# A change to a kernel

A Trainium2 kernel in raw Bass. Each change is traced through the code before it is run; then its result is given, and at the end why.

## The inputs

From the reference program:

~~~python
D_MODEL = 1024
BATCH = 1
SEQ = 1024
DEPTH = 1
DEC_BATCH = 8
DEC_SEQ = 1
PAST_LEN = 2048
PAGE_SIZE = 128
HEAD_DIM = 64
N_Q_HEADS = 8
N_KV_HEADS = 2
GQA_GROUP = N_Q_HEADS // N_KV_HEADS
WINDOW = 128
ROT_DIM = HEAD_DIM // 4
ROPE_THETA = 500000.0
N_HGRN_HEADS = 8
HGRN_DK = 64
HGRN_DV = 64
HGRN_CHUNK = 64
D_ATTN = N_Q_HEADS * HEAD_DIM
D_KV = N_KV_HEADS * HEAD_DIM
D_HGRN_K = N_HGRN_HEADS * HGRN_DK
D_HGRN = N_HGRN_HEADS * HGRN_DV
D_MIX = D_ATTN + D_HGRN
IN_SPLITS = (D_ATTN, D_KV, D_KV, D_HGRN_K, D_HGRN_K, D_HGRN, D_HGRN)
IN_COLS = sum(IN_SPLITS)
D_FF = 2816
EPS = 1e-6
NEG_INF = -1e30
kernel_name = "hymba_swa_sink_hgrn2_macaron_step"
_drawn_inputs = setup_inputs
def setup_inputs(seed: int = 0) -> dict:
    key = jax.random.key(seed)
    ks = jax.random.split(key, 24)
    f32 = jnp.float32
    def w(k, shape, fan_in):
        return jax.random.normal(k, shape, f32) * fan_in ** -0.5
    def gain(k, shape):
        return 1.0 + 0.05 * jax.random.normal(k, shape, f32)
    win_keep = min(WINDOW, PAST_LEN)
    return {
        "x_prompt": jax.random.normal(ks[0], (BATCH, SEQ, D_MODEL), f32),
        "x_sample": jax.random.normal(ks[1], (DEC_BATCH, DEC_SEQ, D_MODEL), f32),
        "cache_win_k": jax.random.normal(ks[2], (DEPTH, DEC_BATCH, win_keep, N_KV_HEADS, HEAD_DIM), f32),
        "cache_win_v": jax.random.normal(ks[3], (DEPTH, DEC_BATCH, win_keep, N_KV_HEADS, HEAD_DIM), f32),
        "state_hgrn": 0.3 * jax.random.normal(ks[4], (DEPTH, DEC_BATCH, N_HGRN_HEADS, HGRN_DK, HGRN_DV), f32),
        "ffn1_pre_g": gain(ks[5], (DEPTH, D_MODEL)),
        "ffn1_post_g": gain(ks[6], (DEPTH, D_MODEL)),
        "ffn1_w_gu": w(ks[7], (DEPTH, D_MODEL, 2 * D_FF), D_MODEL),
        "ffn1_w_down": w(ks[8], (DEPTH, D_FF, D_MODEL), D_FF),
        "mix_pre_g": gain(ks[9], (DEPTH, D_MODEL)),
        "mix_post_g": gain(ks[10], (DEPTH, D_MODEL)),
        "w_in": w(ks[11], (DEPTH, D_MODEL, IN_COLS), D_MODEL),
        "attn_sinks": 0.5 * jax.random.normal(ks[12], (DEPTH, N_Q_HEADS), f32),
        "hgrn_lb": 0.1 * jax.random.normal(ks[13], (DEPTH + 1, D_HGRN_K), f32),
        "hgrn_out_g": gain(ks[14], (DEPTH, HGRN_DV)),
        "w_out": w(ks[15], (DEPTH, D_MIX, D_MODEL), D_MIX),
        "ffn2_pre_g": gain(ks[16], (DEPTH, D_MODEL)),
        "ffn2_post_g": gain(ks[17], (DEPTH, D_MODEL)),
        "ffn2_w_gu": w(ks[18], (DEPTH, D_MODEL, 2 * D_FF), D_MODEL),
        "ffn2_w_down": w(ks[19], (DEPTH, D_FF, D_MODEL), D_FF),
    }
def setup_inputs(seed=0):
    import zlib
    import numpy as np
    out = dict(_drawn_inputs(seed))
    spreads = {}
    factors = {'attn_sinks': 8.0, 'ffn2_post_g': 3.614}
    for name, (base, spread) in spreads.items():
        noise = np.random.default_rng([zlib.crc32(name.encode()), seed]).standard_normal(out[name].shape)
        drawn = base * np.exp(spread * noise) if base else spread * noise
        out[name] = __import__('jax').numpy.asarray(drawn.astype(out[name].dtype))
    for name, factor in factors.items():
        out[name] = (out[name] * factor).astype(out[name].dtype)
    return out
~~~

## The kernel

This version passes the check below. Parts that the changes do not touch are left out, as marked.

~~~python
from contextlib import ExitStack
import numpy as np
import concourse.bass as bass
from concourse import mybir
F32 = mybir.dt.float32
F32R = mybir.dt.float32r
U32 = mybir.dt.uint32
BF16 = mybir.dt.bfloat16
ALU = mybir.AluOpType
ACT = mybir.ActivationFunctionType
AX_X = mybir.AxisListType.X
P = 128
D_MODEL, D_FF = 1024, 2816
N_PROMPT, N_SAMPLE, PAST_LEN = 1024, 8, 2048
TOK = N_PROMPT + N_SAMPLE
NG = 3
GW = TOK // NG
KT = D_MODEL // P
HT = D_FF // P
HEAD, N_HEADS, N_KV, GQA = 64, 8, 2, 4
WINDOW, ROT, THETA = 128, 16, 500000.0
EPS, NEG = 1e-6, -2.0 ** 100
CH = 128
N_CH = N_PROMPT // CH
TPH = 4
POOL_TILES = 3
IN_TILES = 22
F_MIN = 2.0 ** -32
LEVELS = (8, 16, 32, 64)
SUB = 8
FFN_STEPS = HT // 2
FFN_GRANULES, FFN_UNITS = 6, 4 * NG + NG * KT
G_IN = FFN_STEPS * FFN_GRANULES
G_OUT = G_IN + IN_TILES
OUT_TILES = NG * KT
G_FFN2 = G_OUT + OUT_TILES
U_IN = FFN_STEPS * FFN_UNITS
U_OUT = U_IN + NG * IN_TILES
U_FFN2 = U_OUT + NG * KT
UNIT_CREDIT, EVAC_CREDIT, READY_CREDIT = FFN_UNITS, NG, 3
T_K, T_V, T_Q, T_F, T_G = 0, 1, 2, 6, 18
# ... lines 42 to 44 left out
BODIES, BODY_UNITS = 8, 5
V_GAIN = {"ffn1_pre": 0, "ffn1_post": 8, "mix_pre": 16, "mix_post": 24, "ffn2_pre": 32, "ffn2_post": 40}
V_LB0, V_LB1, V_OUTG, V_SINK, V_SINKP, NV = 48, 52, 56, 57, 65, 66
M_LVL, M_SUB, NM = 0, 512, 640
# ... lines 49 to 61 left out
def build(nc, ins, outs):
    ctx = ExitStack()
    with ctx:
# ... lines 65 to 70 left out
        def put(name, shape, dt, offset=None):
            size = (2 if dt == BF16 else 4) * int(np.prod(shape[1:]))
            if offset is None:
                offset = at[0]
                at[0] += (size + 31) // 32 * 32
            assert offset + size <= end, (name, offset + size - end)
            return nc.alloc_sbuf_tensor_at(name, shape, dt, offset=offset)
# ... lines 78 to 80 left out
        ident = put("ident", [P, P], F32)
        ones = put("ones", [P, P], F32)
# ... lines 83 to 86 left out
        w_hi = [put(f"w_hi{s}", [P, 1024], F32R) for s in range(2)]
        w_lo = [put(f"w_lo{s}", [P, 1024], F32R) for s in range(2)]
        x_at = at[0]
        x_hi = put("x_hi", [P, NG, KT, GW], F32R)
        x_lo = put("x_lo", [P, NG, KT, GW], F32R)
        x_end = zone = at[0]
        y = put("y", [P, NG, KT, GW], F32)
        resid = put("resid", [P, NG, KT, GW], F32)
        h_at = at[0]
        h = put("h", [P, NG, 4, GW], F32R)
        sq_bufs = [put("sq_a", [P, KT, GW], F32), put("sq_b", [P, KT, GW], F32, h_at + 4 * GW * 4)]
# ... lines 98 to 104 left out
        rms_y = put("rms_y", [P, 2, GW], F32, silu_at + (NG + 1) * GW * 4)
        at[0] = zone
        sm = put("sm", [P, 2, GQA * 2 * CH], F32)
# ... lines 108 to 112 left out
        band_b = put("band_b", [P, 2 * CH], BF16)
        A = put("A", [P, N_HEADS, CH], F32)
# ... lines 115 to 121 stand in the diff
        state = put("state", [P, TPH, HEAD], F32)
        g_end = put("g_end", [P, TPH], F32)
        mx = put("mx", [P, 2, GQA], F32)
        nm = put("nm", [P, 2, GQA], F32)
        es = put("es", [P, 2, GQA], F32)
        rsum = put("rsum", [P, 2, GQA], F32)
        rden = put("rden", [P, 2, GQA], F32)
        f_s = put("f_s", [P, TPH, N_SAMPLE], F32)
        kg_s = put("kg_s", [P, TPH, N_SAMPLE], F32)
        hi_s = put("hi_s", [P, TPH, N_SAMPLE], F32)
        v_s = put("v_s", [P, N_SAMPLE], F32)
        Q = put("Q", [P, TPH, TOK], F32)
        HQ = put("HQ", [P, TPH, TOK], F32)
        fk_at = at[0]
        FK = put("FK", [P, 5, TOK], F32)
        KR = put("KR", [P, TOK], F32)
        F, KG, HI, v_raw, HG = (FK[:, 0], FK[:, 3]), (FK[:, 1], FK[:, 4]), FK[:, 2], FK[:, 4], FK[:, 0:4]
# ... lines 139 to 147 left out
        x2_hi, x2_lo = x_at + 4 * 2 * KT * GW, x_at + 4 * (NG + 2) * KT * GW
        state_s = put("state_s", [P, TPH, N_SAMPLE, HEAD], F32, x2_hi)
        k_win_s = put("k_win_s", [P, N_SAMPLE, WINDOW], F32, x2_lo)
        v_win_s = put("v_win_s", [P, N_SAMPLE, P], F32, x2_lo + 4096)
        kv_s = put("kv_s", [P, TPH, N_SAMPLE, HEAD], F32, fk_at + 4 * 4 * TOK)
        s_at = [zone + 4 * (NG + 1) * KT * GW]
        def scratch(name, shape):
            buf = put(name, shape, F32, s_at[0])
            s_at[0] += 4 * int(np.prod(shape[1:]))
# ... lines 157 to 168 stand in the diff
        raw_full = [sem(f"raw_full{s}") for s in range(3)]
# ... lines 170 to 182 stand in the diff
        resid_full = [sem(f"resid_full{g}") for g in range(NG)]
# ... lines 184 to 195 stand in the diff
        def _(sp):
            sp.dma_start(resid[:, 0], ins["x"][0]).then_inc(resid_full[0], 16)
            sp.dma_start(vecs[:], ins["vecs"]).then_inc(S["consts_in"], 16)
            sp.dma_start(ident[:], ins["ident"]).then_inc(S["consts_in"], 16)
# ... lines 200 to 240 left out
            def load_out(k, after=2):
                sp.wait_ge(S["w_ready"], G_OUT + k + after)
                sp.dma_start((o_raw if k % 3 == 2 and k < 2 * KT else raw[k % 3])[:], ins["w_out"][k % KT]).then_inc(raw_full[k % 3], 16)
# ... lines 244 to 250 stand in the diff
            sp.dma_start(o_raw[:], ins["w_out"][2]).then_inc(raw_full[2], 16)
            sp.wait_ge(S["st_done"], BODIES)
# ... lines 253 to 297 left out
        def _(pe):
            pe.sem_inc(S["unit_done"], UNIT_CREDIT)
# ... lines 300 to 426 left out
            def body(i):
# ... lines 428 to 479 left out
                def scores(h):
                    for j in range(2):
                        for n in range(2):
                            mm = nc.tensor.matmul(PS[:, 4 + n, j * w:(j + 1) * w], Q[half(n), 2 * h + j, c * CH:(c + 1) * CH],
# ... lines 484 to 498 stand in the diff
                    if h == 0:
# ... lines 500 to 503 left out
                    for a in range(na):
                        for n in range(2):
                            mm = nc.tensor.matmul(PS[half(n), 6, h * 2 * CH:(h + 1) * 2 * CH], v_tok[:, k0 + a, half(n)], pv[:, n, a],
# ... lines 507 to 576 left out
            def out_units(k0, k1):
                for k in range(k0, k1):
                    g = k // KT
                    pe.wait_ge(S["w_ready"], READY_CREDIT + G_OUT + k + 1)
                    if k % KT == 0:
                        pe.wait_ge(S["cat_lo_a"], g + 1)
                        pe.wait_ge(S["cat_lo_h"], g + 1)
                    if k == 0:
                        pe.wait_ge(S["unit_evac"], EVAC_CREDIT + U_OUT)
                    hi, lo = (o_hi, o_lo) if k % 3 == 2 and k < 2 * KT else (w_hi[k % 3], w_lo[k % 3])
                    unit(k % 3, U_OUT + k, [((hi[:, j * P:(j + 1) * P], lo[:, j * P:(j + 1) * P]),
                                             (x_hi[:, g, j, :], x_lo[:, g, j, :])) for j in range(KT)])
# ... lines 589 to 595 stand in the diff
                                              start=True, stop=True)
                mm.then_inc(S["s_scored"], 1)
            def sample_outputs():
                pe.wait_ge(S["qf_done"], 1)
                pe.wait_ge(S["smp_in"], 48)
                nc.tensor.matmul(PS[:, 7, 0:TPH * N_SAMPLE], head_ones[:], qk_s[:].rearrange("p t b -> p (t b)"), start=True, stop=True)
                for t in range(TPH):
                    for b in range(N_SAMPLE):
                        for o in range(2):
                            at_ = t * N_SAMPLE + b
                            mm = nc.tensor.matmul(PS[half(o), 6, at_:at_ + 1], state_s[half(o), t, b, :], qf[half(o), t, b:b + 1],
                                                  start=True, stop=True)
                mm.then_inc(S["s_o_done"], 1)
# ... lines 609 to 615 stand in the diff
                                              hv_s[0:N_SAMPLE, :].rearrange("b (t o v) -> b o t v", o=2, v=HEAD)[:, o],
                                              start=True, stop=True)
                mm.then_inc(S["kvp_done"], 1)
            def sample_attend():
                pe.wait_ge(S["pTs_done"], 1)
                pe.wait_ge(S["vrow_in"], 16)
                for b in range(N_SAMPLE):
                    for n in range(2):
                        at_ = n * N_SAMPLE + b
# ... lines 625 to 632 left out
            for j in range(TPH):
                tr = nc.tensor.transpose(PS[0:N_SAMPLE, 5, j * P:(j + 1) * P], hi_s[:, j, :], ident[:])
            tr.then_inc(S["s_turned"], 1)
            out_units(1, 2)
# ... lines 637 to 677 stand in the diff
        @block.gpsimd
        def _(pool):
            nc.gpsimd.memset(ones[:], 1.0).then_inc(S["ones_done"], 1)
# ... lines 681 to 692 left out
                def fold(g):
                    n = ("S", b + 1, g)
                    q = sq_bufs[sq_no[n]]
                    pool.wait_ge(S["sq_done"], norm_no[n] + 1)
                    nc.gpsimd.tensor_tensor(q[:, 0:KT // 2], q[:, 0:KT // 2], q[:, KT // 2:], ALU.add).then_inc(S["sq_folded"], 1)
# ... lines 698 to 738 left out
                nc.gpsimd.tensor_tensor(dd[:, 6], dd[:, 6], batch(KG[t % 2], b), ALU.mult).then_inc(S["kd_done"], 1)
# ... lines 740 to 742 left out
            for i in range(BODIES):
                body(i)
            def low_attention(g):
# ... lines 746 to 761 stand in the diff
            nc.gpsimd.tensor_tensor(state_s[:].rearrange("p t b v -> p (t b) v"), state_s[:].rearrange("p t b v -> p (t b) v"),
                                    f_s[:].rearrange("p t b -> p (t b)").unsqueeze(2).broadcast_to([P, TPH * N_SAMPLE, HEAD]),
                                    ALU.mult).then_inc(S["sdec_done"], 1)
            pool.wait_ge(S["kv_done"], 1)
# ... lines 766 to 781 stand in the diff
                    gain(o % 3, (30 if o == 2 else 41) + 2 * i + o // 3, V_GAIN["ffn2_pre"])
        @block.scalar
        def _(act):
# ... lines 785 to 809 left out
                def square_y(g):
                    act.wait_ge(S["unit_evac"], EVAC_CREDIT + y_evac[g])
                    square(("F", b, g), y[:, g])
# ... lines 813 to 818 left out
                def square_x(g):
                    square(("S", b + 1, g), resid[:, g])
# ... lines 821 to 957 left out
            def hi_attention(g):
                act.wait_ge(S["attc_done"], BODIES if g else BODIES - 1)
                nc.scalar.activation(x_hi[:, g, 0:TPH], gs(Q, g), ACT.Copy).then_inc(S["cat_hi_a"], 1)
            def hi_hgrn(g):
                act.wait_ge(S["ch_done"], g + 1)
                nc.scalar.activation(x_hi[:, g, TPH:], gs(HQ, g), ACT.Copy).then_inc(S["cat_hi_h"], 1)
            def silu_gates(g):
                nc.scalar.activation(gs(HG, g), gs(HG, g), ACT.Silu).then_inc(S["cg_done"], 1)
            def body(i):
# ... lines 967 to 972 left out
                def exponentials(h):
                    act.wait_ge(S["es_ready"], 2 * i + h + 1)
                    if i:
                        act.wait_ge(S["pt_done"], 2 * i + h - 1)
                    nc.scalar.activation(es[:, h, :], es[:, h, :], ACT.Exp).then_inc(S["es_done"], 1)
                    for q in range(GQA):
# ... lines 979 to 991 stand in the diff
                        act.wait_ge(S["att_done"], 2 * i + h)
                    nc.scalar.activation(pT[:, 0:4 * w].rearrange("p (n c) -> p n c", n=2), PS[:, 4:6, 0:2 * w],
                                         ACT.Copy).then_inc(S["ptc_done"], 1)
# ... lines 995 to 1019 left out
                nc.scalar.activation(g_end[:], gb[:, :, CH - 1], ACT.Exp).then_inc(S["gend_done"], 1)
                exponentials(0)
# ... lines 1022 to 1028 stand in the diff
                    head_log(0, 2, TPH, 6)
                    head_exp(0, 2)
                act.wait_ge(S["kdt_done"], i + 1)
                nc.scalar.activation(kdT[:], PS[:, 7, :], ACT.Copy).then_inc(S["kdtc_done"], 1)
# ... lines 1033 to 1050 stand in the diff
                act.wait_ge(S["o_done"], i + 1)
                nc.scalar.activation(batch(HQ[:, t], b), PS[:, 7, :].rearrange("p (j c) -> p j c", j=TPH),
                                     ACT.Copy).then_inc(S["oc_done"], 1)
# ... lines 1054 to 1059 left out
            ST = slice(N_PROMPT, TOK)
            def out_split(k):
                dst, src = (o_hi, o_raw) if k % 3 == 2 and k < 2 * KT else (w_hi[k % 3], raw[k % 3])
                use = (33, 33, 22)[k % 3] + k // 3
                act.wait_ge(raw_full[k % 3], 16 * use + 16)
                act.wait_ge(S["unit_done"], UNIT_CREDIT + U_OUT + k - 2)
                nc.scalar.activation(dst[:], src[:], ACT.Copy).then_inc(S["w_hi_done"], 1)
# ... lines 1067 to 1078 stand in the diff
            out_split(2)
            head_squares(1)
            act.wait_ge(S["s_turned"], 1)
# ... lines 1082 to 1085 left out
            hi_attention(1)
            act.wait_ge(S["css_done"], 3)
# ... lines 1088 to 1095 stand in the diff
            head_squares(2)
            act.wait_ge(S["s_max"], 1)
            nc.scalar.activation(st_s[0:64, 3:4], st_s[0:64, 3:4], ACT.Exp).then_inc(S["s_exp"], 1)
# ... lines 1099 to 1106 left out
            nc.scalar.activation(pT_s[:], PS[:, 3, 0:64], ACT.Copy).then_inc(S["pTs_done"], 1)
            out_split(10)
# ... lines 1109 to 1148 stand in the diff
        @block.vector
        def _(dve):
            seq = Seq(dve, S["dve_seq"])
            dve.sem_inc(S["unit_evac"], EVAC_CREDIT)
            dve.sem_inc(S["w_ready"], READY_CREDIT)
# ... lines 1154 to 1158 left out
            def split_lo(n, s):
                dve.wait_ge(S["w_hi_done"], n + 1)
                nc.vector.tensor_tensor(w_lo[s][:], raw[s][:], w_hi[s][:].bitcast(F32), ALU.subtract)\
                    .then_inc(S["w_ready"], 1)
            def fold(n):
                q = sq_bufs[sq_no[n]]
                dve.wait_ge(S["sq_done"], norm_no[n] + 1)
                nc.vector.tensor_tensor(q[:, 0:KT // 2], q[:, 0:KT // 2], q[:, KT // 2:], ALU.add).then_inc(S["y_folded"], 1)
# ... lines 1167 to 1169 left out
                nc.vector.tensor_tensor(y[:, g], y[:, g], rb, ALU.mult).then_inc(S["y_scaled"], 1)
# ... lines 1171 to 1207 left out
                            nc.vector.tensor_tensor(silu_g[:, g], PS[:, v % 3, :GW], rms[:, g], ALU.mult).then_inc(S["unit_evac"], 1)
# ... lines 1209 to 1211 left out
                            nc.vector.tensor_tensor(prod[:, g], PS[:, v % 3, :GW], rms[:, g], ALU.mult).then_inc(S["unit_evac"], 1)
# ... lines 1213 to 1258 left out
                        nc.vector.tensor_tensor(y[:, g, m, :], y[:, g, m, :], PS[:, d % 3, :GW], ALU.add).then_inc(S["unit_evac"], 1)
# ... lines 1260 to 1384 left out
            def head_scaled(g):
                dve.wait_ge(S["crms_done"], g + 1)
                nc.vector.tensor_tensor(gs(HQ, g), gs(HQ, g), c_root[:], ALU.mult).then_inc(S["co_done"], 1)
            def head_gated(g):
                dve.wait_ge(S["co_done"], g + 1)
                dve.wait_ge(S["cg_done"], g + 1)
                nc.vector.scalar_tensor_tensor(gs(HQ, g), gs(HQ, g), vecs[:, V_OUTG:V_OUTG + 1], gs(HG, g),
                                               ALU.mult, ALU.mult).then_inc(S["ch_done"], 1)
            def low_hgrn(g):
                dve.wait_ge(S["cat_hi_h"], g + 1)
                nc.vector.tensor_tensor(x_lo[:, g, TPH:], gs(HQ, g), x_hi[:, g, TPH:].bitcast(F32),
                                        ALU.subtract).then_inc(S["cat_lo_h"], 1)
            def body(i):
# ... lines 1398 to 1440 left out
                def sub_max(h):
# ... lines 1442 to 1446 left out
                    seq(nc.vector.scalar_tensor_tensor(per(mx), per(mx), HEAD ** -0.5, sinks, ALU.mult, ALU.max))
                    seq(nc.vector.tensor_scalar(nm[:, h, :], mx[:, h, :], -1.0, None, ALU.mult))
                    nc.vector.tensor_tensor(per(es), sinks, per(mx), ALU.subtract).then_inc(S["es_ready"], 1)
# ... lines 1450 to 1456 stand in the diff
                    if i:
                        dve.wait_ge(S["o_done"], i)
                    dve.wait_ge(S["gend_done"], i + 1)
# ... lines 1460 to 1502 left out
                over(1)
# ... lines 1504 to 1514 stand in the diff
                    level(i + 1, 2)
# ... lines 1516 to 1520 left out
            ST = slice(N_PROMPT, TOK)
            def out_split(k):
                hi, lo, src = (o_hi, o_lo, o_raw) if k % 3 == 2 and k < 2 * KT else (w_hi[k % 3], w_lo[k % 3], raw[k % 3])
                dve.wait_ge(S["w_hi_done"], G_OUT + k + 1)
                nc.vector.tensor_tensor(lo[:], src[:], hi[:].bitcast(F32), ALU.subtract).then_inc(S["w_ready"], 1)
            def out_evac(k):
                dve.wait_ge(S["unit_done"], UNIT_CREDIT + U_OUT + k + 1)
                nc.vector.tensor_copy(y[:, k // KT, k % KT, :], PS[:, k % 3, :GW]).then_inc(S["unit_evac"], 1)
            def scaled(g):
                dve.wait_ge(S["rms_done"], norm_no[("F", 1, g)] + 1)
                rb = rms_y[:, g % 2, :].unsqueeze(1).broadcast_to([P, KT, GW])
                nc.vector.tensor_tensor(y[:, g], y[:, g], rb, ALU.mult).then_inc(S["y_scaled"], 1)
            def added(g):
                dve.wait_ge(S["y_scaled"], NG + g + 1)
                dve.wait_ge(resid_full[g], 32)
                for m in range(KT):
                    st = nc.vector.scalar_tensor_tensor(resid[:, g, m, :], y[:, g, m, :], GAIN_F[1][:, m:m + 1],
# ... lines 1538 to 1547 stand in the diff
            nc.vector.tensor_tensor(qk_s[:], HQ[:, :, ST], kg_s[:], ALU.mult).then_inc(S["qf_done"], 1)
            dve.wait_ge(S["att_done"], 2 * BODIES)
            dve.wait_ge(S["win_out"], 32)
            nc.vector.tensor_copy(pick[0:N_SAMPLE], ident[0:N_SAMPLE, 0:N_SAMPLE].unsqueeze(2).broadcast_to([N_SAMPLE, N_SAMPLE, HEAD]))\
# ... lines 1552 to 1643 stand in the diff
    s, t = np.arange(CH)[:, None], np.arange(CH)[None]
    mixc = np.zeros((P, NM), np.float32)
    for i, b in enumerate(LEVELS):
# ... lines 1647 to 1666 left out
def kernel(**inputs):
# ... lines 1668 to 1671 left out
    arrays = {"x": c(x.reshape(NG, GW, KT, P).transpose(0, 3, 2, 1))}
# ... lines 1673 to 1683 left out
    q, k, v, hq, hf, hi, hg = np.split(w_in, np.cumsum([512, 128, 128, 512, 512, 512])[:6], axis=1)
# ... lines 1685 to 1687 left out
    arrays["w_in"] = c(w_in.reshape(KT, P, IN_TILES, P).transpose(2, 1, 0, 3)).reshape(IN_TILES, P, KT * P)
    w_out = inputs["w_out"][0]
    w_att = w_out[:512].reshape(N_KV, GQA, HEAD, D_MODEL).transpose(1, 0, 2, 3).reshape(512, D_MODEL)
# ... lines 1691 to 1697 stand in the diff
    arrays.update(tables())
    nc = bacc.Bacc("TRN2", target_bir_lowering=False, num_devices=1)
    ins = {k: nc.dram_tensor("in_" + k, v.shape, F32, kind="ExternalInput").ap() for k, v in arrays.items()}
# ... lines 1701 to 1711 left out
    sp = r["out_state"].reshape(2, HEAD, TPH, HEAD).transpose(2, 0, 1, 3).reshape(1, 1, N_HEADS, HEAD, HEAD)
# ... lines 1713 to 1717 left out
~~~

## The check

Each version is built for the chip and then run in the instruction-level simulator with its race detector on. The run must end, and the outputs must be finite and agree with the reference within bounds. A version can fail by a data race, a semaphore race, a deadlock, NaN or inf, wrong values, a read of memory that it has not written, or a refusal by the build. The simulator fills memory that was never written with NaN and refuses most reads of bytes that still belong to an earlier tile.

## Change 1, to the kernel above

~~~diff
--- before.py
+++ after.py
@@ -115,7 +115,6 @@
         v_at = at[0]
         V = put("V", [P, N_CH, P], F32)
         kdT = put("kdT", [P, TPH * CH], F32)
-        diag = put("diag", [P, GQA, CH], F32)
         v_tok = put("v_tok", [P, N_CH, P], F32)
         St = put("St", [P, 2 * TPH, HEAD], F32)
         state_at = at[0]
@@ -157,12 +156,12 @@
             assert s_at[0] <= state_at
             return buf
         hv_s = scratch("hv_s", [P, N_HEADS * HEAD])
-        pick = scratch("pick", [P, N_SAMPLE, HEAD])
         v_row = scratch("v_row", [P, P])
         sT = scratch("sT", [P, 2 * N_SAMPLE * GQA])
         pT_s = scratch("pT_s", [P, 2 * N_SAMPLE * GQA])
         p_s = scratch("p_s", [P, WINDOW])
         st_s = scratch("st_s", [P, 6])
+        pick = put("pick", [P, N_SAMPLE, HEAD], F32, zone + 4 * KT * GW)
         qf = put("qf", [P, TPH, N_SAMPLE], F32, x2_hi + 8192)
         qk_s = put("qk_s", [P, TPH, N_SAMPLE], F32, x2_hi + 8192 + 128)
         PS = ctx.enter_context(nc.psum_tensor("PS", [P, 8, 512], F32))
@@ -170,13 +169,13 @@
         for n in ("consts_in w_gained w_hi_done w_ready unit_done unit_evac x_split_lo x_split_hi x_new y_scaled "
                   "sq_done ss_done sq_folded y_folded root_done rms_done spilled gain_done ones_done y_zero silu_done "
                   "h_ready mixc_in rope_in smp_in out_in win_out sig_done fmax_done ln_done rot_done rot_read roped vtp_done "
-                  "vtok_done scan_done vt_done vc_done gend_done a_done kd_done diag_done "
+                  "vtok_done scan_done vt_done vc_done gend_done a_done kd_done divided "
                   "band_done dif0 dif1 dif2 dif3 dif4 dif5 dec0 dec1 dec2 dec3 dec4 dec5 dec6 dec7 qk0 qk1 qk2 qk3 qk4 qk7 "
                   "lvl0 lvl1 lvl2 lvl3 lvl4 "
                   "kdt_done kdtc_done o_done oc_done s_done st_done mem_zero sc_done es_ready es_done "
                   "exp_done rd_done pt_done ptc_done att_done attc_done csq_done css_done croot_done "
                   "crms_done co_done cg_done ch_done cat_hi_a cat_hi_h cat_lo_a cat_lo_h x_split_lo_late "
-                  "s_turned vrow_done hv_done vrow_in qf_done pick_done kcol_done s_scored s_o_done sT_done hqs_done sT_turned s_max s_exp "
+                  "s_turned vrow_done hv_done vrow_in qf_done pick_done kcol_done y2_sq y2_folded y2_scaled x2_half x2_hi x2_low s_scored s_o_done sT_done hqs_done sT_turned s_max s_exp "
                   "s_prob sP_turned pTs_done s_att_done s_attc_done kvp_done kv_done sdec_done snew_done half_in "
                   "h_hi_done h_lo_done dve_seq cleared").split():
             sem(n)
@@ -184,12 +183,12 @@
         S = sems
         norms = [("S", 0, g) for g in range(NG)]
         norms += [("F", 0, g) for g in range(NG)] + [("S", 1, g) for g in range(NG)]
-        norms += [("F", 1, 0), ("F", 1, 1), ("S", 2, 0), ("S", 2, 1), ("F", 1, 2), ("S", 2, 2)]
+        norms += [("F", 1, 0), ("S", 2, 0), ("F", 1, 1), ("S", 2, 1), ("F", 1, 2), ("S", 2, 2)]
         norms += [("F", 2, g) for g in range(NG)]
         norm_no = {n: i for i, n in enumerate(norms)}
         sq_no = {n: 1 if n in (("F", 0, 2), ("S", 0, 1), ("S", 1, 1), ("S", 2, 0), ("S", 2, 1), ("S", 2, 2), ("F", 2, 2)) else 0 for n in norms}
         fold_no = {n: k for k, n in enumerate(n for n in norms if n[0] == "S")}
-        y_fold_no = {n: k for k, n in enumerate(n for n in norms if n[0] == "F" and (n[1] == 1 or n[2] == 0))}
+        y_fold_no = {n: k for k, n in enumerate(n for n in norms if n[0] == "F" and (n[2] == 0 or n == ("F", 1, 1)))}
         GAIN_F = {0: half_gain[:, 0, :], 1: vecs[:, V_GAIN["mix_post"]:V_GAIN["mix_post"] + 8], 2: half_gain[:, 1, :]}
         block = ctx.enter_context(nc.Block())
         @block.sync
@@ -244,7 +243,7 @@
             load_out(3, 1)
             sp.wait_ge(S["unit_done"], UNIT_CREDIT + U_OUT)
             sp.dma_start(state_s[:], ins["state"]).then_inc(S["smp_in"], 16)
-            sp.dma_start(k_win_s[:, :, 0:WINDOW - 1], ins["k_cache"]).then_inc(S["smp_in"], 16)
+            sp.dma_start(k_win_s[:], ins["k_cache"]).then_inc(S["smp_in"], 16)
             sp.dma_start(v_win_s[0:WINDOW - 1], ins["v_cache"]).then_inc(S["smp_in"], 16)
             load_out(4, 1)
             sp.wait_ge(S["o_done"], BODIES)
@@ -484,15 +483,14 @@
                                                   KR[half(n), k0 * CH:(c + 1) * CH], start=False, stop=True, skip_group_check=True)
                     mm.then_inc(S["sc_done"], 1)
                 def probs_by_key(h):
-                    pe.wait_ge(S["diag_done"], 2 * i + h + 1)
+                    pe.wait_ge(S["divided"], 2 * i + h + 1)
                     pe.wait_ge(S["exp_done"], 2 * i + 2)
                     if h:
                         pe.wait_ge(S["ptc_done"], 2 * i + 1)
                     for q in range(GQA):
                         for a in range(na):
                             at_ = (q % 2) * w + a * CH
-                            mm = nc.tensor.matmul(PS[:, 4 + q // 2, at_:at_ + CH], sm[:, h, q * w + a * CH:q * w + (a + 1) * CH],
-                                                  diag[:, q, :], start=True, stop=True)
+                            mm = nc.tensor.transpose(PS[:, 4 + q // 2, at_:at_ + CH], sm[:, h, q * w + a * CH:q * w + (a + 1) * CH], ident[:])
                     mm.then_inc(S["pt_done"], 1)
                 def attend(h):
                     pe.wait_ge(S["ptc_done"], 2 * i + h + 1)
@@ -589,7 +587,6 @@
             half = lambda o: slice(HEAD * o, HEAD * (o + 1))
             def sample_scores():
                 pe.wait_ge(S["kcol_done"], 1)
-                pe.wait_ge(S["croot_done"], 3)
                 for b in range(N_SAMPLE):
                     for n in range(2):
                         mm = nc.tensor.matmul(PS[:, 4 + n, b * GQA:(b + 1) * GQA], k_win_s[half(n), b, :], Q[half(n), :, N_PROMPT + b],
@@ -609,7 +606,6 @@
             def sample_values():
                 pe.wait_ge(S["hv_done"], 1)
                 pe.wait_ge(S["pick_done"], 1)
-                pe.wait_ge(S["croot_done"], 4)
                 for b in range(N_SAMPLE):
                     for o in range(2):
                         mm = nc.tensor.matmul(PS[half(o), 4 + b // 2, 256 * (b % 2):256 * (b % 2) + 256], pick[0:N_SAMPLE, b, :],
@@ -637,41 +633,70 @@
             pe.wait_ge(S["vrow_done"], 1)
             pe.wait_ge(S["hv_done"], 1)
             head_sums(1, 0, TPH, 4)
-            out_units(2, 5)
+            out_units(2, 3)
+            pe.wait_ge(S["croot_done"], 3)
+            sample_values()
+            out_units(3, 4)
+            pe.wait_ge(S["kv_done"], 1)
+            sample_outputs()
             sample_scores()
-            sample_outputs()
-            out_units(5, 6)
+            out_units(4, 5)
             pe.wait_ge(S["sT_done"], 1)
             nc.tensor.transpose(PS[0:W, 4, 0:WINDOW], sT[:], ident[:])\
                 .then_inc(S["sT_turned"], 1)
-            out_units(6, 7)
+            out_units(5, 6)
             pe.wait_ge(S["hqs_done"], 1)
             pe.wait_ge(S["s_exp"], 2)
             head_sums(2, 0, TPH, 4)
-            out_units(7, 8)
+            out_units(6, 7)
             pe.wait_ge(S["s_prob"], 1)
             nc.tensor.transpose(PS[:, 3, 0:W], p_s[0:W, :], ident[0:W, 0:W]).then_inc(S["sP_turned"], 1)
-            out_units(8, 9)
+            out_units(7, 8)
             sample_attend()
-            sample_values()
-            out_units(9, 14)
-            pe.wait_ge(S["kv_done"], 1)
+            out_units(8, 12)
+            pe.wait_ge(S["s_attc_done"], 1)
             norm_sum(("F", 1, 0))
-            out_units(14, 18)
+            out_units(12, 17)
+            norm_sum(("S", 2, 0))
+            out_units(17, 18)
             norm_sum(("F", 1, 1))
-            out_units(18, 20)
-            norm_sum(("S", 2, 0))
-            out_units(20, OUT_TILES)
+            out_units(18, 23)
             norm_sum(("S", 2, 1))
-            def x_ready(g):
-                pe.wait_ge(S["x_split_lo"], NG * 2 + g + 1)
-                pe.wait_ge(S["x_split_lo_late"], NG * 2 + g + 1)
-            def by_then(g):
+            out_units(23, OUT_TILES)
+            def last_sum(part):
+                i = norm_no[("F", 1, 2)]
+                pe.wait_ge(S["y2_folded"], part + 1)
+                if part == 0:
+                    pe.wait_ge(S["root_done"], i - 1)
+                for m in range(2):
+                    mm = nc.tensor.matmul(PS[:, 3 + i % 2, :GW], ones[:], sq_bufs[sq_no[("F", 1, 2)]][:, KT // 2 * part + m, :],
+                                          start=(part == 0 and m == 0), stop=(part == 1 and m == 1))
+                if part:
+                    mm.then_inc(S["ss_done"], 1)
+            def pair_unit(g, o, halves=False):
                 if g == 0:
-                    norm_sum(("F", 1, 2))
-                elif g == 2:
-                    norm_sum(("S", 2, 2))
-            pair_by_group(G_FFN2, U_FFN2, x_ready, by_then)
+                    pe.wait_ge(S["w_ready"], READY_CREDIT + G_FFN2 + o + 1)
+                bank = (2 * g + o) % 3
+                pe.wait_ge(S["unit_evac"], U_FFN2 + 2 * g + o + 1)
+                for k in range(KT):
+                    if halves and k % (KT // 2) == 0:
+                        pe.wait_ge(S["x2_low"], 2 * k // KT + 1)
+                    wh, wl, vh, vl = w_hi[o][:, k * P:(k + 1) * P], w_lo[o][:, k * P:(k + 1) * P], x_hi[:, g, k, :], x_lo[:, g, k, :]
+                    nc.tensor.matmul(PS[:, bank, :GW], wh, vh, start=(k == 0), stop=False)
+                    nc.tensor.matmul(PS[:, bank, :GW], wh, vl, start=False, stop=False)
+                    mm = nc.tensor.matmul(PS[:, bank, :GW], wl, vh, start=False, stop=(k == KT - 1))
+                mm.then_inc(S["unit_done"], 1)
+            last_sum(0)
+            pe.wait_ge(S["x_split_lo_late"], NG * 2 + 1)
+            pair_unit(0, 0)
+            last_sum(1)
+            pair_unit(0, 1)
+            pe.wait_ge(S["x_split_lo_late"], NG * 2 + 2)
+            pair_unit(1, 0)
+            pair_unit(1, 1)
+            pair_unit(2, 0, halves=True)
+            norm_sum(("S", 2, 2))
+            pair_unit(2, 1)
             ffn(G_FFN2, U_FFN2, 1, 2)
             for g in range(1, NG):
                 norm_sum(("F", 2, g))
@@ -746,16 +771,6 @@
                 pool.wait_ge(S["cat_hi_a"], g + 1)
                 nc.gpsimd.tensor_tensor(x_lo[:, g, 0:TPH], Q[:, :, g * GW:(g + 1) * GW],
                                         x_hi[:, g, 0:TPH].bitcast(F32), ALU.subtract).then_inc(S["cat_lo_a"], 1)
-            def border_low(g):
-                pool.wait_ge(S["x_split_hi"], NG * 2 + g + 1)
-                t = slice(0, POOL_TILES)
-                nc.gpsimd.tensor_tensor(x_lo[:, g, t], resid[:, g, t], x_hi[:, g, t].bitcast(F32), ALU.subtract)\
-                    .then_inc(S["x_split_lo"], 1)
-            def border_fold(g):
-                n = ("S", 2, g)
-                q = sq_bufs[sq_no[n]]
-                pool.wait_ge(S["sq_done"], norm_no[n] + 1)
-                nc.gpsimd.tensor_tensor(q[:, 0:KT // 2], q[:, 0:KT // 2], q[:, KT // 2:], ALU.add).then_inc(S["sq_folded"], 1)
             low_attention(0)
             low_attention(1)
             pool.wait_ge(S["s_o_done"], 1)
@@ -766,16 +781,11 @@
             pool.wait_ge(S["sdec_done"], 1)
             nc.gpsimd.tensor_tensor(state_s[:], state_s[:], kv_s[:], ALU.add).then_inc(S["snew_done"], 1)
             low_attention(2)
-            border_low(0)
-            border_fold(0)
             gain(0, 41, V_GAIN["ffn2_pre"])
-            border_low(1)
             gain(1, 41, V_GAIN["ffn2_pre"])
-            border_fold(1)
             gain(2, 30, V_GAIN["ffn2_pre"])
             gain(0, 42, V_GAIN["ffn2_pre"])
-            border_low(2)
-            border_fold(2)
+            pool.wait_ge(S["x_new"], 2 * NG)
             nc.gpsimd.memset(y[:], 0.0).then_inc(S["y_zero"], 1)
             with pool.Fori(1, FFN_STEPS) as i:
                 for o in range(4):
@@ -979,13 +989,12 @@
                         last = nc.scalar.activation(sm[:, h, q * w:(q + 1) * w], PS[:, 4 + q // 2, (q % 2) * w:(q % 2 + 1) * w], ACT.Exp,
                                                     bias=nm[:, h, q:q + 1], scale=HEAD ** -0.5, accum_out=rsum[:, h, q:q + 1])
                     last.then_inc(S["exp_done"], 1)
-                def reciprocals(h):
+                def divide(h):
                     act.wait_ge(S["rd_done"], 2 * i + h + 1)
-                    if 2 * i + h:
-                        act.wait_ge(S["pt_done"], 2 * i + h)
                     for q in range(GQA):
-                        last = nc.scalar.activation(diag[:, q, :], ident[:], ACT.Copy, scale=rden[:, h, q:q + 1])
-                    last.then_inc(S["diag_done"], 1)
+                        part = sm[:, h, q * w:(q + 1) * w]
+                        last = nc.scalar.activation(part, part, ACT.Copy, scale=rden[:, h, q:q + 1])
+                    last.then_inc(S["divided"], 1)
                 def probs(h):
                     act.wait_ge(S["pt_done"], 2 * i + h + 1)
                     if 2 * i + h:
@@ -1022,7 +1031,7 @@
                 unit_end(0)
                 if b and t < TPH - 1:
                     logs(t + 1)
-                reciprocals(0)
+                divide(0)
                 unit_end(1)
                 if i == BODIES - 1:
                     act.wait_ge(S["css_done"], 2)
@@ -1033,18 +1042,19 @@
                 exponentials(1)
                 unit_end(2)
                 if i == BODIES - 1:
-                    act.wait_ge(S["unit_done"], UNIT_CREDIT + U_OUT - 2)
-                    hi_attention(0)
+                    act.wait_ge(S["unit_evac"], EVAC_CREDIT + U_OUT - 2)
+                    silu_gates(0)
                 probs(0)
                 if i < BODIES - 1:
                     first_decays(i + 1)
-                reciprocals(1)
+                divide(1)
                 if i < BODIES - 1:
                     decay(i + 1, 1)
+                if i == BODIES - 1:
+                    hi_attention(0)
                 unit_end(3)
                 if i == BODIES - 1:
-                    act.wait_ge(S["unit_evac"], EVAC_CREDIT + U_OUT)
-                    silu_gates(0)
+                    hi_hgrn(0)
                 probs(1)
                 if i < BODIES - 1:
                     decay(i + 1, 2)
@@ -1067,12 +1077,19 @@
             def square_y(g):
                 act.wait_ge(S["unit_evac"], EVAC_CREDIT + U_OUT + KT * (g + 1))
                 square(("F", 1, g), y[:, g])
+            half_of = lambda a: slice(KT // 2 * a, KT // 2 * (a + 1))
+            def square_last(a):
+                n = ("F", 1, 2)
+                act.wait_ge(S["unit_evac"], EVAC_CREDIT + U_OUT + 2 * KT + KT // 2 * (a + 1))
+                act.wait_ge(S["ss_done"], norm_no[("F", 1, 1)] + 1)
+                nc.scalar.activation(sq_bufs[sq_no[n]][:, half_of(a)], y[:, 2, half_of(a)], ACT.Square, scale=D_MODEL ** -0.5)\
+                    .then_inc(S["sq_done" if a else "y2_sq"], 1)
             def border_hi(g):
                 act.wait_ge(S["x_new"], NG + g + 1)
                 nc.scalar.activation(x_hi[:, g], resid[:, g], ACT.Copy).then_inc(S["x_split_hi"], 1)
             def square_x(g):
                 square(("S", 2, g), resid[:, g])
-            hi_hgrn(0)
+            act.wait_ge(S["unit_evac"], EVAC_CREDIT + U_OUT)
             silu_gates(1)
             silu_gates(2)
             act.preload_act_table_set("natural_log_exp_and_others")
@@ -1088,8 +1105,8 @@
             head_log(1, 0, TPH, 4)
             head_exp(1, 3)
             out_split(4)
+            out_split(5)
             hi_hgrn(1)
-            out_split(5)
             out_split(6)
             out_split(7)
             act.wait_ge(S["hqs_done"], 1)
@@ -1109,40 +1126,46 @@
             act.wait_ge(S["s_att_done"], 1)
             nc.scalar.activation(Q[:, :, ST], PS[:, 3, 0:TPH * N_SAMPLE].rearrange("p (t b) -> p t b", t=TPH),
                                  ACT.Copy).then_inc(S["s_attc_done"], 1)
-            out_split(11)
-            out_split(12)
             act.wait_ge(S["out_in"], 64)
             act.wait_ge(S["s_attc_done"], 1)
             hi_attention(2)
-            out_split(13)
+            out_split(11)
             hi_hgrn(2)
-            out_split(14)
+            out_split(12)
             act.wait_ge(S["cat_lo_h"], NG)
             square_y(0)
+            out_split(13)
+            out_split(14)
+            inverse(("F", 1, 0))
             out_split(15)
             out_split(16)
-            inverse(("F", 1, 0))
+            border_hi(0)
             out_split(17)
+            square_x(0)
             out_split(18)
             square_y(1)
             out_split(19)
-            border_hi(0)
+            inverse(("S", 2, 0))
             out_split(20)
-            square_x(0)
             inverse(("F", 1, 1))
             out_split(21)
+            square_last(0)
             out_split(22)
-            inverse(("S", 2, 0))
+            border_hi(1)
             out_split(23)
-            border_hi(1)
+            square_x(1)
             split_hi(0, 67, 41, U_OUT + 22)
-            square_x(1)
             split_hi(1, 68, 41, U_OUT + 23)
-            square_y(2)
             inverse(("S", 2, 1))
+            square_last(1)
             split_hi(2, 69, 30, U_OUT + 24)
             inverse(("F", 1, 2))
-            border_hi(2)
+            for a in range(2):
+                if a:
+                    act.wait_ge(S["x_new"], 2 * NG)
+                else:
+                    act.wait_ge(S["x2_half"], 1)
+                nc.scalar.activation(x_hi[:, 2, half_of(a)], resid[:, 2, half_of(a)], ACT.Copy).then_inc(S["x2_hi"], 1)
             square_x(2)
             inverse(("S", 2, 2))
             ffn(U_FFN2, 1, [41, 41, 30], 66, 2, lambda: None)
@@ -1450,7 +1473,7 @@
                 def over(h):
                     dve.wait_ge(S["exp_done"], 2 * i + h + 1)
                     if i:
-                        dve.wait_ge(S["diag_done"], 2 * i + h - 1)
+                        dve.wait_ge(S["divided"], 2 * i + h - 1)
                     seq(nc.vector.tensor_tensor(rsum[:, h, :], rsum[:, h, :], es[:, h, :], ALU.add))
                     nc.vector.reciprocal(rden[:, h, :], rsum[:, h, :]).then_inc(S["rd_done"], 1)
                 def states():
@@ -1504,11 +1527,11 @@
                 weights_low(2)
                 if not after:
                     head_scaled(0)
+                    head_gated(0)
                 unit_end(3)
                 states()
                 if not after:
                     weights_low(3)
-                    head_gated(0)
                     return
                 if after:
                     decayed(i + 1, 0)
@@ -1538,10 +1561,38 @@
                                                         resid[:, g, m, :], ALU.mult, ALU.add)
                 st.then_inc(S["x_new"], 1)
             def border_low(g):
-                t = slice(POOL_TILES, KT)
                 dve.wait_ge(S["x_split_hi"], NG * 2 + g + 1)
-                nc.vector.tensor_tensor(x_lo[:, g, t], resid[:, g, t], x_hi[:, g, t].bitcast(F32), ALU.subtract)\
+                nc.vector.tensor_tensor(x_lo[:, g], resid[:, g], x_hi[:, g].bitcast(F32), ALU.subtract)\
                     .then_inc(S["x_split_lo_late"], 1)
+            def border_fold(g):
+                n = ("S", 2, g)
+                q = sq_bufs[sq_no[n]]
+                dve.wait_ge(S["sq_done"], norm_no[n] + 1)
+                nc.vector.tensor_tensor(q[:, 0:KT // 2], q[:, 0:KT // 2], q[:, KT // 2:], ALU.add).then_inc(S["sq_folded"], 1)
+            half_of = lambda a: slice(KT // 2 * a, KT // 2 * (a + 1))
+            def last_fold(a):
+                q = sq_bufs[sq_no[("F", 1, 2)]]
+                if a:
+                    dve.wait_ge(S["sq_done"], norm_no[("F", 1, 2)] + 1)
+                else:
+                    dve.wait_ge(S["y2_sq"], 1)
+                lo, hi = KT // 2 * a, KT // 2 * a + 2
+                nc.vector.tensor_tensor(q[:, lo:hi], q[:, lo:hi], q[:, hi:hi + 2], ALU.add).then_inc(S["y2_folded"], 1)
+            def last_new(a):
+                t = half_of(a)
+                dve.wait_ge(S["rms_done"], norm_no[("F", 1, 2)] + 1)
+                rb = rms_y[:, 0, :].unsqueeze(1).broadcast_to([P, KT // 2, GW])
+                nc.vector.tensor_tensor(y[:, 2, t], y[:, 2, t], rb, ALU.mult).then_inc(S["y2_scaled"], 1)
+                dve.wait_ge(S["y2_scaled"], a + 1)
+                dve.wait_ge(resid_full[2], 32)
+                for m in range(t.start, t.stop):
+                    st = nc.vector.scalar_tensor_tensor(resid[:, 2, m, :], y[:, 2, m, :], GAIN_F[1][:, m:m + 1],
+                                                        resid[:, 2, m, :], ALU.mult, ALU.add)
+                st.then_inc(S["x_new" if a else "x2_half"], 1)
+            def last_low(a):
+                t = half_of(a)
+                dve.wait_ge(S["x2_hi"], a + 1)
+                nc.vector.tensor_tensor(x_lo[:, 2, t], resid[:, 2, t], x_hi[:, 2, t].bitcast(F32), ALU.subtract).then_inc(S["x2_low"], 1)
             low_hgrn(0)
             out_split(2)
             nc.vector.tensor_tensor(qf[:], HQ[:, :, ST], f_s[:], ALU.mult)
@@ -1552,92 +1603,103 @@
                 .then_inc(S["pick_done"], 1)
             out_evac(0)
             out_split(3)
-            head_scaled(1)
             out_evac(1)
             out_split(4)
+            head_scaled(1)
+            out_evac(2)
+            dve.wait_ge(S["smp_in"], 48)
+            nc.vector.tensor_copy(k_win_s[:, :, WINDOW - 1], KR[:, ST]).then_inc(S["kcol_done"], 1)
+            out_split(5)
             head_gated(1)
-            out_evac(2)
-            out_split(5)
-            low_hgrn(1)
+            dve.wait_ge(S["kvp_done"], 1)
+            dve.wait_ge(S["kcol_done"], 1)
+            for t in range(TPH):
+                src = PS[:, 4:8, :].rearrange("p a (b t v) -> p t (a b) v", b=2, t=TPH)[:, t]
+                kvp = nc.vector.tensor_tensor(kv_s[:, t], src, kg_s[:, t, :].unsqueeze(2).broadcast_to([P, N_SAMPLE, HEAD]), ALU.mult)
+            kvp.then_inc(S["kv_done"], 1)
             out_evac(3)
             out_split(6)
-            dve.wait_ge(S["smp_in"], 48)
-            nc.vector.tensor_copy(k_win_s[:, :, WINDOW - 1], KR[:, ST]).then_inc(S["kcol_done"], 1)
-            out_evac(4)
-            out_split(7)
+            low_hgrn(1)
+            dve.wait_ge(S["s_o_done"], 1)
+            small = lambda bank: PS[:, bank, 0:TPH * N_SAMPLE].rearrange("p (t b) -> p t b", t=TPH)
+            seq(nc.vector.tensor_tensor(qk_s[:], hi_s[:], small(7), ALU.mult))
+            nc.vector.tensor_tensor(HQ[:, :, ST], qk_s[:], small(6), ALU.add).then_inc(S["hqs_done"], 1)
             dve.wait_ge(S["s_scored"], 1)
             for n in range(2):
                 turn = nc.vector.tensor_copy(sT[:, 32 * n:32 * n + 32], PS[:, 4 + n, 0:32])
             turn.then_inc(S["sT_done"], 1)
-            dve.wait_ge(S["s_o_done"], 1)
-            small = lambda bank: PS[:, bank, 0:TPH * N_SAMPLE].rearrange("p (t b) -> p t b", t=TPH)
-            seq(nc.vector.tensor_tensor(qk_s[:], hi_s[:], small(7), ALU.mult))
-            nc.vector.tensor_tensor(HQ[:, :, ST], qk_s[:], small(6), ALU.add).then_inc(S["hqs_done"], 1)
-            out_evac(5)
+            out_evac(4)
+            out_split(7)
             dve.wait_ge(S["sT_turned"], 1)
             sink = vecs[0:64, V_SINKP:V_SINKP + 1]
             seq(nc.vector.tensor_reduce(st_s[0:64, 0:1], PS[0:64, 4, 0:WINDOW], AX_X, ALU.max))
             seq(nc.vector.scalar_tensor_tensor(st_s[0:64, 1:2], st_s[0:64, 0:1], HEAD ** -0.5, sink, ALU.mult, ALU.max))
             seq(nc.vector.tensor_scalar(st_s[0:64, 2:3], st_s[0:64, 1:2], -1.0, None, ALU.mult))
             nc.vector.tensor_tensor(st_s[0:64, 3:4], sink, st_s[0:64, 1:2], ALU.subtract).then_inc(S["s_max"], 1)
+            out_evac(5)
             out_split(8)
-            out_evac(6)
             dve.wait_ge(S["s_exp"], 2)
             seq(nc.vector.tensor_tensor(st_s[0:64, 4:5], st_s[0:64, 4:5], st_s[0:64, 3:4], ALU.add))
             seq(nc.vector.reciprocal(st_s[0:64, 5:6], st_s[0:64, 4:5]))
             nc.vector.tensor_scalar(p_s[0:64], p_s[0:64], st_s[0:64, 5:6], None, ALU.mult).then_inc(S["s_prob"], 1)
+            out_evac(6)
             out_split(9)
+            head_scaled(2)
             out_evac(7)
-            head_scaled(2)
             out_split(10)
+            head_gated(2)
             out_evac(8)
-            head_gated(2)
             out_split(11)
-            dve.wait_ge(S["kvp_done"], 1)
-            for t in range(TPH):
-                src = PS[:, 4:8, :].rearrange("p a (b t v) -> p t (a b) v", b=2, t=TPH)[:, t]
-                kvp = nc.vector.tensor_tensor(kv_s[:, t], src, kg_s[:, t, :].unsqueeze(2).broadcast_to([P, N_SAMPLE, HEAD]), ALU.mult)
-            kvp.then_inc(S["kv_done"], 1)
             out_evac(9)
+            low_hgrn(2)
             out_split(12)
             out_evac(10)
             out_split(13)
+            fold(("F", 1, 0))
             out_evac(11)
             out_split(14)
-            low_hgrn(2)
             out_evac(12)
+            scaled(0)
             out_split(15)
-            fold(("F", 1, 0))
             out_evac(13)
+            added(0)
             out_split(16)
             out_evac(14)
             out_split(17)
-            scaled(0)
+            border_low(0)
             out_evac(15)
             out_split(18)
-            added(0)
+            border_fold(0)
             out_evac(16)
             out_split(19)
             fold(("F", 1, 1))
             out_evac(17)
             out_split(20)
-            border_low(0)
             out_evac(18)
+            scaled(1)
             out_split(21)
-            scaled(1)
             out_evac(19)
+            added(1)
             out_split(22)
-            added(1)
             out_evac(20)
+            last_fold(0)
             out_split(23)
             out_evac(21)
             border_low(1)
+            split_lo(G_FFN2, 0)
             out_evac(22)
-            split_lo(G_FFN2, 0)
+            border_fold(1)
+            split_lo(G_FFN2 + 1, 1)
             out_evac(23)
-            split_lo(G_FFN2 + 1, 1)
-            fold(("F", 1, 2))
-            ffn(G_FFN2, U_FFN2, 1, 2, lambda: None, {(0, 1): lambda: scaled(2), (1, 0): lambda: added(2), (1, 1): lambda: border_low(2)})
+            last_fold(1)
+            def last_halves():
+                last_new(0)
+                last_new(1)
+            def last_lows():
+                last_low(0)
+                last_low(1)
+                border_fold(2)
+            ffn(G_FFN2, U_FFN2, 1, 2, lambda: None, {(0, 0): last_halves, (0, 1): last_lows})
 def tables():
     ident = np.eye(P, dtype=np.float32)
     head_ones = np.kron(np.eye(2), np.ones((HEAD, HEAD))).astype(np.float32)
@@ -1691,7 +1753,8 @@
     w_out = np.concatenate([w_att, w_out[512:]], axis=0)
     arrays["w_out"] = c(w_out.reshape(KT, P, KT, P).transpose(2, 1, 0, 3)).reshape(KT, P, KT * P)
     kc, vc = inputs["cache_win_k"][0], inputs["cache_win_v"][0]
-    arrays["k_cache"] = c(kc[:, 1:].reshape(N_SAMPLE, WINDOW - 1, P).transpose(2, 0, 1))
+    arrays["k_cache"] = np.zeros((P, N_SAMPLE, WINDOW), np.float32)
+    arrays["k_cache"][:, :, :WINDOW - 1] = kc[:, 1:].reshape(N_SAMPLE, WINDOW - 1, P).transpose(2, 0, 1)
     arrays["v_cache"] = c(vc[:, 1:].reshape(N_SAMPLE, WINDOW - 1, P).transpose(1, 0, 2))
     arrays["state"] = c(inputs["state_hgrn"][0].reshape(N_SAMPLE, TPH, 2, HEAD, HEAD)
                         .transpose(2, 3, 1, 0, 4)).reshape(P, TPH, N_SAMPLE, HEAD)
~~~

### Trace

1. Hunks in order.
- `diag` (2048 B) leaves; `pick` moves from scratch to `zone + 4 * KT * GW`.
- `diag_done` leaves; `divided` and six `y2_`/`x2_` semaphores arrive.
- `norms` is reordered, and `y_fold_no` loses `("F", 1, 2)`.
- `k_win_s` is loaded whole; the host pads with zeros.
- `probs_by_key` transposes `sm` into banks 4 and 5.
- PE sample work moves, and `sample_values` runs before scores and outputs.
- The last group's norm and FFN2 border split into halves (`last_sum`, `pair_unit`).
- Pool loses `border_low` and `border_fold`, and waits `x_new` before clearing `y`.
- ACT gets `divide`, `square_last`, an earlier `silu_gates(0)` and `hi_hgrn(0)`.
- DVE takes the whole border and a new out-projection order.

2. Does scratch still fit below `state_at`? Removing `diag` lowers `state_at` by 2048 B. `pick` is 8·64·4 = 2048 B and leaves scratch. The balance is unchanged.

3. `pick` covers zone+11008 to 13056, which is the start of `y[:, 1]`. `out_evac(8)` is the first out-projection write there. DVE waits `kvp_done` before `out_evac(3)`, so `sample_values` has read `pick`. The body buffer formerly at those bytes has left-out neighbours; DVE writes `pick` only after `att_done` 16 and `win_out` 32.

4. Softmax division. `divide(h)` waits `rd_done` 2i+h+1, which follows `exp_done` through `over`, so the in-place scale sees finished `sm` and `rsum`. PE waits `divided` 2i+h+1. In body 1, `over(0)` waits `divided` 1, the earlier use of `rden[0]`. `exponentials(0)` waits `pt_done` 1 before rewriting `sm[0]`; in body 7 the values are 13 and 13. The transpose is F32 in and F32 out to PSUM, which the Trainium skill allows, transposes keeping the input dtype. No accumulation is involved.

5. Could `hi_hgrn(0)` inside body 7 deadlock or race? ACT runs `silu_gates(0)`, then `divide(1)`, `hi_attention(0)`, `unit_end(3)`, `hi_hgrn(0)`. DVE runs `over(1)` before `head_scaled(0)` and `head_gated(0)`, and both precede its `unit_end(3)`. U_OUT = 396 + 66 = 462; the wait for evacuation U_OUT−2 covers unit 459, the last of group 0, so `x_hi[:, 0]` is free and its gates are evacuated.

6. `sample_values` writes banks 4 to 7. Banks 4 to 7 held `head_sums(1,...)`: `croot_done` 3 follows its reading. Banks 5 and 7 had held the turned rows before that: `vrow_done` and `hv_done` are waited. ACT passed `attc_done` in `hi_attention(1)` before `head_log(1)`. Next, PE waits `kv_done` before outputs (6, 7) and scores (4, 5), so DVE's read is over.

7. `kv_s` lies on `FK[:, 4]` and `KR`: 4·8·64·4 = 8192 B against 8256 B. The early write ends at 8192 B, short of `KR[:, ST]`, which is the last 32 B; `win_out` 32 precedes it. `k_win_s` is loaded in full, and `smp_in` 48 orders all three loads before its last column is written.

8. Cycle test of the out-projection. DVE reaches `kvp_done` after `out_split(5)`; PE needs `out_units(2,3)` and `croot_done` 3, which ACT supplies before `out_split(4)`. DVE `out_split(6)` needs ACT `hi_hgrn(1)`, which needs `head_gated(1)`, earlier on DVE. `hqs` and `sT` need PE work placed before unit 4. `low_hgrn(2)` follows `out_evac(9)`, while ACT's `out_split(12)` waits only through unit 9. `added(0)` precedes DVE split 16; ACT has issued split 16 before `border_hi(0)`. No cycle closes.

9. Norm indices are F10 = 9, S20 = 10, F11 = 11, S21 = 12, F12 = 13, S22 = 14. The ACT increments of `sq_done` run in that order, with `square_last(1)` giving `sq_done` 14. `square_last(0)` waits `ss_done` 12 before reusing buffer 0. `last_sum(0)` writes bank 4 and waits `root_done` 12, so F11's value there is consumed. S21 uses bank 3. Part 1 accumulates in bank 4 with no start, and the intervening unit uses bank 0. `y_fold_no` gives F00, F10, F11, F20 = 0 to 3, matching four folds.

10. `pair_unit`: U_FFN2 = 486, divisible by 3. Unit v waits evacuation v+1, hence v−3 is evacuated given credit 3. Group 0 waits `x_split_lo_late` 7, group 1 waits 8, group 2 waits `x2_low` 1 and 2. `last_halves` needs F12's root; `last_sum(1)` is issued after only one pair unit, so no evacuation held by the callback is needed.

11. The pool's clear of `y` waits `x_new` 6, incremented by the final half of `last_new`; both halves' reads are earlier on DVE.

12. Remaining counts: `y_scaled` now ends group 2 at 5 rather than 6. A later FFN2 wait on an absolute value would hang; that wait is in left-out lines, so it is not settled. `square_x(0)` also moves ahead of unit 16, so its order against pool's `low_attention(2)` reading `Q` depends on hidden offsets and loads.

13. The printed waits close the moved samples, the halves and the softmax. The riskiest new access is `kv_s` over `KR`, closed by `att_done` 16 and `win_out` 32. The main open hazard is a hang over the shortened `y_scaled` count; the second is a race on a square buffer. On the printed lines the forecast is a pass, with moderate confidence.

Verdict before the run: it passes the check (chance of passing: 57 in 100).

### Result

The version deadlocked.

~~~text
DeadlockException: Deadlock detected!
simulate(): machine quiescent with 6 timeline(s) still parked — deadlock:
  Core 0: DVE waits for an instruction of its own.
  The program has branches, so an instruction said to be still to come may never run.
  Core 0: DVE is stuck at I-10872 (EventSemaphore, just before kernel.py:1198): y_scaled (Sem112) is 6 and must be >= 7. DVE I-10882 (TensorTensor, kernel.py:1193) would add 1, but comes 9 instructions after this wait, on the same engine; 1 more instruction would add to it.
  Core 0: PL is stuck at I-10919 (EventSemaphore): barrier_Pool_Activation_PE_DVE_SP_gather (Sem96) is 1 and must be >= 4. SP I-10916 (Drain, just after kernel.py:207) would add 1, but comes 5 instructions after I-428, where SP is stuck; 2 more instructions would add to it.
  Core 0: PE is stuck at I-10913 (EventSemaphore, just after kernel.py:338): barrier_Pool_Activation_PE_DVE_SP_release (Sem97) is 0 and must be >= 1. PL I-10920 (EventSemaphore) would add 4, but comes 1 instruction after I-10919, where PL is stuck.
  Core 0: SP is stuck at I-428 (DMACopy, kernel.py:207): x_new (Sem111) is 6 and must be >= 7. DVE I-10880 (TensorScalarPtr, kernel.py:1198) would add 1, but comes 8 instructions after I-10872, where DVE is stuck; 2 more instructions would add to it.
  Core 0: ACT is stuck at I-8668 (Activation, kernel.py:818): x_new (Sem111) is 6 and must be >= 7. DVE I-10880 (TensorScalarPtr, kernel.py:1198) would add 1, but comes 8 instructions after I-10872, where DVE is stuck; 2 more instructions would add to it.
~~~

## Trying a fix

Step 12 found this: `y_scaled` ends group 2 at 5, so the next scale gives DVE's 6, not 7. `last_new` credits only `y2_scaled`. Its second half must credit `y_scaled`, as it does `x_new`. The stuck SP and ACT `x_new` waits follow from this.

~~~diff
--- before.py
+++ after.py
@@ -1583,6 +1583,6 @@
                 dve.wait_ge(S["rms_done"], norm_no[("F", 1, 2)] + 1)
                 rb = rms_y[:, 0, :].unsqueeze(1).broadcast_to([P, KT // 2, GW])
-                nc.vector.tensor_tensor(y[:, 2, t], y[:, 2, t], rb, ALU.mult).then_inc(S["y2_scaled"], 1)
-                dve.wait_ge(S["y2_scaled"], a + 1)
+                nc.vector.tensor_tensor(y[:, 2, t], y[:, 2, t], rb, ALU.mult).then_inc(S["y_scaled" if a else "y2_scaled"], 1)
+                dve.wait_ge(S["y_scaled" if a else "y2_scaled"], 2 * NG if a else 1)
                 dve.wait_ge(resid_full[2], 32)
                 for m in range(t.start, t.stop):
~~~

Three scales of the first norm, two from `scaled` and one from the second half make 6, so the half's own wait for `2 * NG` is met and the next scale reaches 7. The first half keeps its private wait. No instruction moves. The remaining risk is in the left-out waits on `y_scaled` and in a race or wrong value in the tail that the hang hid; the single missing credit makes a pass likely. Chance of passing: 80 in 100.

The patched version passed the check.

The run confirms that the missing credit was the hang and that the tail it hid holds no fault the check finds; the patched version was not run on a chip. The patch cures the fault: it restores the count and still makes each half wait for its own multiply. It gives up neither the halves nor an overlap. One extra increment of `y_scaled`, after the second half's wait on `y2_scaled`, would restore the same count; it was not run.

## Why change 1 failed

The deciding rule is that a `>=` wait hangs when no increment that could satisfy it can come before it. It comes from the code and the message. Before the change each block's three scales kept the shared count in step. The Trainium skill, "Debugging Trainium Hangs", lists unsatisfiable semaphore waits as a cause of hangs, so a chip would hang too.

The trace in hindsight. Step 12 had the fault in hand: "`y_scaled` now ends group 2 at 5 rather than 6". It then set it aside because the later wait is in left-out lines, and step 13 forecast a pass.

The printed `dve.wait_ge(S["y_scaled"], NG + g + 1)` pointed to the answer, since it shows block 1 counting on from block 0's three. The FFN2 wait itself is in left-out lines, but the message shows that it counts on in the same way: it needs 7, one more than six.

Step 13's "The printed waits close the moved samples, the halves and the softmax" holds for the halves' own waits; what is false there is the forecast of a pass, against a hazard that the step itself called the main one. The second hazard named in step 12, `square_x(0)` against `low_attention(2)` reading `Q`, is unsettled by the printed offsets; the patched version leaves that order unchanged, and it passed.

To carry over. When a change replaces one producer of a running semaphore by new names, recount the old semaphore's total up to every later block that waits on it. A surviving wait of the form `NG + g + 1` shows that the count runs on from block to block, and so which total a later block is likely to expect.
